# Decoder block: gated linear attention, sliding-window attention and gated convolutional FFN

A Trainium2 kernel in raw Bass, and a series of changes to it. Each change is traced through the code, then its result is given.

The sync engine streams weights as quads of four 128-row chunks into two slots of `raw`; the scalar engine writes the high part `whi` (`hi_done`), the Vector engine writes the remainder `wlo` (`lo_done`), and the tensor engine forms each product with three matmuls, counting finished quads in `quad_used`. Projection groups fill the four banks of `psA`, signalled by `proj_done` and `quad_used` and handed back through `proj_free` or `g_scaled`. Between the matmul steps, `extras(s)` on the scalar, Vector and tensor engines runs the two attentions by way of `psB`. The output projection is added into `hres` under `bank_done` and `bank_free`, `turn_u` transposes `hres` through `psB`, and runtime `Fori` loops carry the FFN. Order between engines comes from explicit semaphore counts, and so does most order between dependent instructions of one engine.

## The inputs

The reference program's inputs, by name, type and shape:

~~~text
x: float32 [1, 512, 2048]
positions: int32 [1, 512]
attn_norm: float32 [1, 2048]
w_in: float32 [1, 2048, 4368]
w_a_up: float32 [1, 16, 512]
b_a_up: float32 [1, 512]
gla_norm: float32 [1, 256]
sinks: float32 [1, 16]
w_out: float32 [1, 2048, 2048]
ffn_norm: float32 [1, 2048]
w_gate: float32 [1, 2048, 5632]
w_up: float32 [1, 2048, 5632]
conv_w: float32 [1, 3, 5632]
conv_b: float32 [1, 5632]
w_down: float32 [1, 5632, 2048]
final_norm: float32 [2048]
~~~

## The kernel

This version passes the check below. Parts that the changes do not touch are left out, as marked.

~~~python
from contextlib import ExitStack
import numpy as np
import concourse.bass as bass
from concourse import mybir
F32 = mybir.dt.float32
F32R = mybir.dt.float32r
I32 = mybir.dt.int32
U32 = mybir.dt.uint32
ALU = mybir.AluOpType
ACT = mybir.ActivationFunctionType
AX = mybir.AxisListType
P = 128
SEQ, DM = 512, 2048
TT = SEQ // P
KT = DM // P
NW = 512
QC = 4
GH, DK, DV, RANK, CH = 4, 128, 256, 16, 64
NCH = SEQ // CH
SH, KVH, HD, WIN = 16, 2, 64, 128
THETA, EPS, NEG = 10000.0, 1e-6, -1e30
DFF = 5632
FB = DFF // NW
FT = DFF // P
C_GQ, C_GK, C_GV, C_GG = 0, 512, 1024, 2048
C_GA = 3072
C_SQ = C_GA + RANK
C_SK = C_SQ + SH * HD
SMALL = RANK + 2 * KVH * HD
Q_KQ = 4
Q_REST = Q_KQ + 8
Q_OUT = 36
Q_FFN = Q_OUT + 16
Q_LOOP = Q_FFN + 8
Q_LAST = Q_LOOP + 12 * (FB - 1)
Q_END = Q_LAST + 4
S_PREP = 64
S_GLA = 72
S_KROPE = 84
S_QROPE = (97, 113)
S_SWA = 106
UNITS = KVH * TT * 4
R_ATTN, R_FFN, R_GN, R_BA, R_ALL = 0, 16, 32, 34, 38
TWO_PI = 6.283185307179586
# ... lines 45 to 47 left out
MAGIC = 12582912.0
PI_IN = 3.1415925
Y_ACT = 768
def unit_of(u):
    return u // 16, (u % 16) // 4, 4 * (u // 16) + u % 4
def loaded(q):
    return 16 * (q // 2 + 1) + 32 * min(q // 2 + 1, 2)
def build(nc, x, positions, attn_norm, w_in, w_a_up, b_a_up, gla_norm, sinks, w_out, ffn_norm,
# ... lines 56 to 58 left out
    def place(name, shape, dt=F32, at=None):
        size = 4 * int(np.prod(shape[1:]))
        off = top[0] if at is None else at
        if at is None:
            top[0] += (size + 31) // 32 * 32
        return nc.alloc_sbuf_tensor_at(name, shape, dt, offset=off), off
# ... lines 65 to 107 left out
    S, _ = place("S", [P, 2, DV])
# ... lines 109 to 126 left out
    psA = ctx.enter_context(nc.psum_tensor("psA", [P, 4, 512], F32))
    psB = ctx.enter_context(nc.psum_tensor("psB", [P, 4, 512], F32))
    ps = (psA, psB)
    def sem(name):
        return ctx.enter_context(nc.semaphore(name))
# ... lines 132 to 143 left out
    a_ready, a_turned, alow_ready = sem("a_ready"), sem("a_turned"), sem("alow_ready")
    rb_done, rb_ready = sem("rb_done"), sem("rb_ready")
    silu_scaled, conv_done = sem("silu_scaled"), sem("conv_done")
    g_scaled, hg_ready, y_act = sem("g_scaled"), sem("hg_ready"), sem("y_act")
    u_turned, u_hi, u_lo = sem("u_turned"), sem("u_hi"), sem("u_lo")
    proj_done, proj_free = sem("proj_done"), sem("proj_free")
    z_done, z_abs, z_exp, z_ln, z_min, z_la = (sem(n) for n in ("z_done", "z_abs", "z_exp", "z_ln", "z_min", "z_la"))
    bcum, e_pos, e_neg, to_last, e_last, e_dec = (sem(n) for n in ("bcum", "e_pos", "e_neg", "to_last", "e_last", "e_dec"))
# ... lines 152 to 160 left out
    mix_hi, mix_lo = sem("mix_hi"), sem("mix_lo")
    bank_done, bank_free = sem("bank_done"), sem("bank_free")
    conv_in, conv_mid, silu_done, h_hi, h_lo = (sem(n) for n in ("conv_in", "conv_mid", "silu_done", "h_hi", "h_lo"))
    gain_loaded, y_ready, stored = sem("gain_loaded"), sem("y_ready"), sem("stored")
    w_in_r = w_in.rearrange("o (c p) n -> p (o c) n", p=P)
    w_out_r = w_out.rearrange("o (c p) n -> p (o c) n", p=P)
    w_gate_r = w_gate.rearrange("o (c p) n -> p (o c) n", p=P)
    w_up_r = w_up.rearrange("o (c p) n -> p (o c) n", p=P)
    w_down_r = w_down.rearrange("o (c p) n -> p (o c) n", p=P)
    x_r = x.rearrange("o (t p) d -> p (o t) d", p=P)
    out_r = out.rearrange("o (t p) d -> p (o t) d", p=P)
    groups = [(C_GV, "v"), (C_GV + NW, "v"), (C_SQ, "sq"), (C_SQ + NW, "sq"), (C_GG, "gg"), (C_GG + NW, "gg")]
    def pf_after(G):
        return 3 + 4 * G
    def quad(t, slot, width=NW):
        return t[:, slot, 0:QC * width].rearrange("p (c n) -> p c n", c=QC)
    def proj_full(eng, G, f):
        if f < 3:
            before = 0 if isinstance(G, int) and G == 0 else 3 * G - 1
            eng.wait_ge(proj_done, before + f + 1)
        else:
            eng.wait_ge(quad_used, 4 * G + 4)
    def bank_full(eng, g, f, q_last):
        if f < 3:
            eng.wait_ge(bank_done, 3 * g + f + 1)
        else:
            eng.wait_ge(quad_used, q_last + 1)
    block = ctx.enter_context(nc.Block())
    @block.sync
    def _(sp):
        def load(q, src, slot, first=False):
            sp.lower_ap_dma(src)
            if not first:
                sp.wait_ge(lo_done, q - 1)
            sp.dma_start(quad(raw, slot), src).then_inc(raw_loaded[slot], 16)
        def load_narrow(q):
            if q >= 2:
                sp.wait_ge(lo_done, q - 1)
            dst = quad(raw, q % 2, SMALL)
            rows = w_in_r[:, QC * q:QC * q + QC, :]
            for to, col, n in ((0, C_SK, P), (P, C_GA, RANK), (P + RANK, C_SK + P, P)):
# ... lines 202 to 246 left out
    def _(pool):
        steps = [0]
        def step(ins):
            steps[0] += 1
            ins.then_inc(pool_step, 1)
            pool.wait_ge(pool_step, steps[0])
# ... lines 253 to 273 left out
        def inverse_root(n, val, res):
            pool.wait_ge(ms_ready, n + 1)
            pool.tensor_tensor(res, val, mhalf[:, 0:1], ALU.pow).then_inc(rstd_ready, 1)
# ... lines 277 to 287 left out
        def scale_silu(b):
            for j in range(4):
                pool.wait_ge(silu_done, 4 * b + j + 1)
                pool.tensor_tensor(sg[:, j, :], sg[:, j, :], rB[:, :], ALU.mult).then_inc(silu_scaled, 1)
        pool.wait_ge(rb_ready, 2)
        scale_silu(0)
        with pool.Fori(1, FB) as b:
# ... lines 295 to 304 left out
    def _(act):
        def split_hi(q, slot, n=QC * NW, used=True):
            act.wait_ge(raw_loaded[slot], loaded(q) if isinstance(q, int) else 8 * (q - slot) + 80)
            if used:
                act.wait_ge(quad_used, q - 1)
            act.activation(whi[:, slot, 0:n], raw[:, slot, 0:n], ACT.Copy).then_inc(hi_done, 1)
        def square_sum(t, n, count, j):
            if not isinstance(count, int) or count >= 2:
                act.wait_ge(sq_sum, count - 1)
            act.activation(junk[:, j, :], hres[:, t, NW * n:NW * n + NW], ACT.Square,
                           accum_out=ss[:, t, n:n + 1]).then_inc(sq_sum, 1)
        def u_split_hi(r, ft):
            act.wait_ge(u_turned, KT * r + ft + 1)
            act.activation(ahi[:, (ft, (8 + ft) % KT)[r], :], psB[:, ft % 4, :], ACT.Copy,
                           scale=pc[:, (R_ATTN, R_FFN)[r] + ft:(R_ATTN, R_FFN)[r] + ft + 1]).then_inc(u_hi, 1)
        act.wait_ge(cols_ready, 2)
        for ft in range(KT):
            u_split_hi(0, ft)
            if ft == 0:
                split_hi(0, 0, QC * SMALL, used=False)
            if ft % 4 == 0:
                act.wait_ge(x_loaded[ft // 4], 16)
            square_sum(ft % 4, ft // 4, ft, ft % 2)
            if ft == 3:
                split_hi(1, 1, QC * SMALL, used=False)
            if ft in (8, 12):
                split_hi(ft // 4, ft // 4 % 2, QC * SMALL)
        def gla_prep(h, k):
            if k == 0:
                act.wait_ge(z_done, h + 1)
                act.activation(t1[:, :], psB[:, 0, :], ACT.Abs, bias=pc[:, R_BA + h:R_BA + h + 1]).then_inc(z_abs, 1)
                act.wait_ge(z_abs, h + 1)
                act.activation(t1[:, :], t1[:, :], ACT.Exp, scale=-1.0).then_inc(z_exp, 1)
                act.wait_ge(z_exp, h + 1)
                act.activation(t1[:, :], t1[:, :], ACT.Ln, bias=1.0).then_inc(z_ln, 1)
            if k == 2:
                act.wait_ge(bcum, h + 1)
                act.activation(t1[:, :], bc[:, :], ACT.Exp, scale=1.0 / 16).then_inc(e_pos, 1)
                act.activation(t2[:, :], bc[:, :], ACT.Exp, scale=-1.0 / 16).then_inc(e_neg, 1)
                last = bc[:, :].rearrange("p (n c) -> p n c", c=CH)[:, :, CH - 1:CH].rearrange("p n c -> p (n c)")
                if h >= 2:
                    act.wait_ge(s_ready, 7 * (h - 1))
                act.activation(dec[:, h % 2, :], last, ACT.Exp, scale=1.0 / 16).then_inc(e_dec, 1)
            if k == 3:
                act.wait_ge(to_last, h + 1)
                act.activation(t3[:, :], t3[:, :], ACT.Exp, scale=1.0 / 16).then_inc(e_last, 1)
            if k == 4:
                act.wait_ge(kd_turned, h + 1)
                act.activation(kdT[:, h % 2, :, :], psB[:, 0, :].rearrange("p (t d) -> p t d", d=DK), ACT.Copy)\
                   .then_inc(kd_ready, 1)
# ... lines 355 to 360 left out
        def gla_norm_out(m):
            act.wait_ge(o_rstd, m + 1)
            act.activation(on[:, m % 2, :], psB[:, 2, 0:DV], ACT.Copy, scale=g_rs[:, m % 2:m % 2 + 1]).then_inc(o_norm, 1)
# ... lines 364 to 380 left out
        def swa_out(u):
            _, n, tile = unit_of(u)
            act.wait_ge(pv_done, u + 1)
            act.activation(sq[:, tile, P * n:P * n + P], psB[:, 3, 0:P], ACT.Copy)\
               .then_inc(so_ready, 1)
        def extras(s):
            m = s - S_GLA
            if 0 <= m < 8 * GH and m % 2 == 1:
                gla_square(m // 2)
                gla_norm_out(m // 2)
            for h in range(GH):
                if 0 <= s - (S_PREP + 8 * h) < 8:
                    gla_prep(h, s - (S_PREP + 8 * h))
            if 0 <= s - S_SWA - 2 < UNITS:
                swa_pT(s - S_SWA - 2)
            if 0 <= s - S_SWA < UNITS:
                swa_exp(s - S_SWA)
            if 0 <= s - S_SWA - 3 < UNITS:
                swa_out(s - S_SWA - 3)
        def gate_silu_part(g):
            for f in range(4 * g, 4 * g + 4):
                act.wait_ge(g_scaled, f + 1)
                act.activation(gsil[:, f % 4, :], gsil[:, f % 4, :], ACT.Silu).then_inc(gate_silu, 1)
# ... lines 404 to 412 left out
        for n, (_, kind) in enumerate(groups):
            for j in range(4):
# ... lines 415 to 417 left out
                for s in range(4 * q, 4 * q + 4):
                    if s == 4 * Q_REST + 16 * n + 15 and kind == "v":
                        for f in range(4):
                            proj_full(act, 3 + n, f)
                            act.activation(v[:, f, NW * n:NW * n + NW], psA[:, f, :], ACT.Copy, scale=rstd[:, f:f + 1])\
                               .then_inc(proj_free, 1)
                    extras(s)
        split_hi(Q_OUT, 0)
# ... lines 426 to 428 left out
        def mix_tile(m):
            kt = (8 + m) % KT
            if kt >= 8:
                act.activation(ahi[:, kt, :], sq[:, kt - 8, :], ACT.Copy).then_inc(mix_hi, 1)
            else:
                act.wait_ge(gla_mixed, kt + 1)
# ... lines 435 to 442 left out
        def h_square(n, t):
            act.wait_ge(bank_free, 4 * n + t + 1)
            act.wait_ge(sq_sum, 16 + 4 * n + t - 1)
            act.activation(junk[:, t % 2, :], hres[:, t, bass.ts(n, NW)], ACT.Square,
                           accum_out=ss[:, t, bass.ds(n, 1)]).then_inc(sq_sum, 1)
# ... lines 448 to 465 left out
        def gate_in(b, j, g):
            act.wait_ge(bank_free, 4 * g + j + 1)
            if not isinstance(b, int) or b or j >= 2:
                act.wait_ge(silu_done, 4 * b + j - 1)
            act.activation(conv[:, j % 2, :], gate[:, j % 2, :], ACT.Identity, scale=cw[:, 2, bass.ds(4 * b + j, 1)],
                           bias=cw[:, 3, bass.ds(4 * b + j, 1)]).then_inc(conv_in, 1)
        def gate_silu_out(b, j):
            act.wait_ge(conv_done, 4 * b + j + 1)
            act.activation(sg[:, j, :], conv[:, j % 2, :], ACT.Silu).then_inc(silu_done, 1)
        def gate_evac(b, g, first=False):
            if not first:
                act.wait_ge(h_lo, 4 * b)
            gate_in(b, 0, g)
            for j in range(4):
                if j < 3:
                    gate_in(b, j + 1, g)
                gate_silu_out(b, j)
        def hidden_hi(b, g):
            for j in range(4):
                act.wait_ge(bank_free, 4 * g + j + 1)
                act.activation(hT_hi[:, j, :], sg[:, j, :], ACT.Copy).then_inc(h_hi, 1)
        split_hi(Q_FFN + 4, 0)
# ... lines 488 to 504 left out
        for n in range(4):
            if n < 3:
                split_hi(Q_LAST + n + 1, (n + 1) % 2)
            if n >= 1:
                for t in range(TT):
                    act.wait_ge(bank_free, 24 * FB + 4 * (n - 1) + t + 1)
                    square_sum(t, n - 1, 32 + 4 * (n - 1) + t, t % 2)
        for t in range(TT):
            act.wait_ge(bank_free, 24 * FB + 12 + t + 1)
            square_sum(t, 3, 32 + 12 + t, t % 2)
        for t in range(TT):
# ... lines 516 to 519 left out
    def _(dve):
        setups = [0]
        def step(ins):
            setups[0] += 1
            ins.then_inc(setup_step, 1)
            dve.wait_ge(setup_step, setups[0])
        def split_lo(q, slot, n=QC * NW):
            dve.wait_ge(hi_done, q + 1)
            dve.tensor_tensor(wlo[:, slot, 0:n], raw[:, slot, 0:n], whi[:, slot, 0:n].bitcast(F32), ALU.subtract)\
               .then_inc(lo_done, 1)
        def mean_square(r, t, count, with_diag=True):
            dve.wait_ge(sq_sum, count)
            dve.tensor_reduce(ms[:, t:t + 1], ss[:, t, :], AX.X, ALU.add).then_inc(ms_step, 1)
            dve.wait_ge(ms_step, TT * r + t + 1)
            dve.tensor_scalar(ms[:, t:t + 1], ms[:, t:t + 1], 1.0 / DM, EPS, ALU.mult, ALU.add).then_inc(ms_ready, 1)
        def make_diag(r, t):
            dve.wait_ge(rstd_ready, TT * r + t + 1)
            if r:
                dve.wait_ge(rb_done, r)
            dve.tensor_scalar(diag[:, t, :], ident[:, :], rstd[:, t:t + 1], None, ALU.mult).then_inc(diag_ready, 1)
        def u_split_lo(r, ft):
            g = (R_ATTN, R_FFN)[r] + ft
            dve.wait_ge(u_hi, KT * r + ft + 1)
            to = (ft, (8 + ft) % KT)[r]
            dve.scalar_tensor_tensor(out=alo[:, to, :], in0=psB[:, ft % 4, :], scalar=pc[:, g:g + 1],
                                     in1=ahi[:, to, :].bitcast(F32), op0=ALU.mult, op1=ALU.subtract).then_inc(u_lo, 1)
        def spread_rstd(r):
            dve.wait_ge(rb_done, r + 1)
            dve.tensor_copy(rB[:, :], psB[:, 0, :]).then_inc(rb_ready, 1)
        dve.wait_ge(rows_turned, 3)
        dve.tensor_copy(pc[:, :], psA[:, 0, 0:R_ALL]).then_inc(cols_ready, 1)
        dve.tensor_copy(cw[:, :, :], psA[:, 0, 64:64 + 4 * FT].rearrange("p (a f) -> p a f", a=4)).then_inc(cols_ready, 1)
        dve.wait_ge(cols_ready, 2)
        for ft in range(KT):
            u_split_lo(0, ft)
            if ft == 0:
                split_lo(0, 0, QC * SMALL)
            if ft == 3:
                split_lo(1, 1, QC * SMALL)
            if ft in (8, 12):
                split_lo(ft // 4, ft // 4 % 2, QC * SMALL)
        split_lo(4, 0)
        for t in range(TT):
            mean_square(0, t, 12 + t + 1)
        for t in range(TT):
            make_diag(0, t)
        def gla_prep(h, k):
            kh, qh = kq[:, h, :], kq[:, 4 + h, :]
            if k == 0:
                dve.wait_ge(z_abs, h + 1)
                if h >= 1:
                    dve.wait_ge(e_neg, h)
                dve.tensor_scalar(t2[:, :], psB[:, 0, :], pc[:, R_BA + h:R_BA + h + 1], 0.0, ALU.add, ALU.min).then_inc(z_min, 1)
            if k == 1:
                dve.wait_ge(z_min, h + 1)
                dve.wait_ge(z_ln, h + 1)
                dve.tensor_tensor(t2[:, :], t2[:, :], t1[:, :], ALU.subtract).then_inc(z_la, 1)
                dve.wait_ge(z_la, h + 1)
                dve.tensor_tensor_scan(bc[:, :], keep[:, :], t2[:, :], 0.0, ALU.mult, ALU.add).then_inc(bcum, 1)
            if k == 2:
                dve.wait_ge(bcum, h + 1)
                if h >= 1:
                    dve.wait_ge(kd_turned, h)
                b3 = bc[:, :].rearrange("p (n c) -> p n c", c=CH)
                dve.tensor_tensor(t3[:, :].rearrange("p (n c) -> p n c", c=CH),
                                  b3[:, :, CH - 1:CH].broadcast_to([P, NCH, CH]), b3, ALU.subtract).then_inc(to_last, 1)
            if k == 3:
                dve.wait_ge(e_pos, h + 1)
                dve.scalar_tensor_tensor(out=qh, in0=qh, scalar=DK ** -0.5, in1=t1[:, :], op0=ALU.mult, op1=ALU.mult).then_inc(q_e, 1)
                dve.wait_ge(e_last, h + 1)
                dve.tensor_tensor(t3[:, :], t3[:, :], kh, ALU.mult).then_inc(k_d, 1)
                dve.wait_ge(e_neg, h + 1)
                dve.tensor_tensor(kh, kh, t2[:, :], ALU.mult).then_inc(k_e, 1)
# ... lines 593 to 613 left out
        def gla_ms(m):
            dve.wait_ge(o_sq, m + 1)
            if m >= 2:
                dve.wait_ge(o_rstd, m - 1)
            dve.tensor_scalar(g_ms[:, m % 2:m % 2 + 1], g_ss[:, m % 2:m % 2 + 1], 1.0 / DV, EPS, ALU.mult, ALU.add).then_inc(o_ms, 1)
# ... lines 619 to 626 left out
        def rope(src, part):
            if part == 0:
                for a in range(0, P, 64):
                    dve.tensor_tensor(rtmp[a:a + 32, :], src[a + 32:a + 64, :], sinT[a + 32:a + 64, :], ALU.mult)
                    ins = dve.tensor_tensor(rtmp[a + 32:a + 64, :], src[a:a + 32, :], sinT[a:a + 32, :], ALU.mult)
                rope_steps[0] += 1
                ins.then_inc(rope_step, 1)
                dve.wait_ge(rope_step, rope_steps[0])
            else:
                rope_steps[0] += 1
                dve.tensor_tensor(src, src, cosT[:, :], ALU.mult).then_inc(rope_step, 1)
                dve.wait_ge(rope_step, rope_steps[0])
                return dve.tensor_tensor(src, src, rtmp[:, :], ALU.add)
        def swa_max(u):
# ... lines 641 to 652 left out
            dve.scalar_tensor_tensor(out=k[:, 1, :], in0=k[:, 0, :], scalar=-HD ** -0.5, in1=nsink[:, hs],
                                     op0=ALU.mult, op1=ALU.min).then_inc(negm, 1)
            dve.wait_ge(negm, u + 1)
            dve.tensor_tensor(k[:, 2, :], sink_b[:, hs], k[:, 1, :], ALU.add).then_inc(sinkm, 1)
        def swa_norm(u):
            c0 = 0 if unit_of(u)[1] else WIN
            k = s_small[:, u % 3, :, :]
            dve.wait_ge(p_exp, 2 * u + 2)
            dve.wait_ge(sink_exp, u + 1)
            dve.tensor_tensor(k[:, 3, :], k[:, 3, :], k[:, 2, :], ALU.add).then_inc(den, 1)
            dve.wait_ge(den, u + 1)
            dve.reciprocal(k[:, 4, :], k[:, 3, :]).then_inc(rden, 1)
            dve.wait_ge(rden, u + 1)
            for e in range(2):
                ins = dve.tensor_scalar(prob[:, u % 3, e, c0:], prob[:, u % 3, e, c0:], k[:, 4, e:e + 1], None, ALU.mult)
            ins.then_inc(p_ready, 1)
        def extras(s):
            m = s - S_GLA
            if 0 <= m < 8 * GH:
                gla_state(m // 8, m % 8)
            if -1 <= m < 8 * GH - 1 and m % 2 == 1:
                gla_scores((m + 1) // 2)
            if 0 <= m < 8 * GH and m % 2 == 1:
                gla_ms(m // 2)
            if 0 <= m - 2 < 8 * GH and m % 2 == 1:
                gla_out((m - 2) // 2)
            if 0 <= s - S_SWA < UNITS:
                swa_max(s - S_SWA)
            for h in range(GH):
                if 0 <= s - (S_PREP + 8 * h) < 8:
                    gla_prep(h, s - (S_PREP + 8 * h))
            k = s - S_KROPE
            if k == 0:
                dve.wait_ge(proj_free, 1)
                dve.wait_ge(trig_ready, 2)
                rope(kraw[:, :], 0)
            if k == 1:
                ins = rope(kraw[:, :], 1)
                rope_steps[0] += 1
                ins.then_inc(rope_step, 1)
                dve.wait_ge(rope_step, rope_steps[0])
                for i in range(KVH):
                    for a in range(0, P, HD):
                        ins = dve.tensor_copy(kdup[a:a + HD, i, :], kraw[HD * i:HD * i + HD, :])
                ins.then_inc(k_ready, 1)
            for g in range(2):
                k = s - S_QROPE[g]
                if 0 <= k < 8:
                    f = 4 * g + k // 2
                    if k == 0:
                        dve.wait_ge(proj_free, pf_after(4 + g + 1))
                    if k % 2 == 0:
                        if f:
                            dve.wait_ge(q_ready, f)
                        rope(sq[:, f, :], 0)
                    else:
                        rope(sq[:, f, :], 1).then_inc(q_ready, 1)
        for m in range(2):
            proj_full(dve, 0, (1, 3)[m])
            both = psA[:, 1 + m, 0:2 * (RANK + P)].rearrange("p (t n) -> p t n", t=2)
            r = rstd[:, 2 * m:2 * m + 2].rearrange("p (t o) -> p t o", o=1)
            dve.tensor_tensor(atok[:, 2 * m:2 * m + 2, :], both[:, :, 0:RANK], r.broadcast_to([P, 2, RANK]), ALU.mult).then_inc(a_ready, 1)
            dve.tensor_tensor(sv[:, 2 * m:2 * m + 2, :], both[:, :, RANK:], r.broadcast_to([P, 2, P]), ALU.mult).then_inc(proj_free, 1)
        spread_rstd(0)
        proj_full(dve, 0, 0)
        dve.wait_ge(rb_ready, 1)
        dve.tensor_tensor(kraw[:, :], psA[:, 0, :], rB[:, :], ALU.mult).then_inc(proj_free, 1)
        split_lo(5, 1)
        dve.wait_ge(a_turned, 1)
        dve.tensor_copy(alow[:, :], psB[0:RANK, 1, :]).then_inc(alow_ready, 1)
        dve.wait_ge(small_loaded, 64)
        step(dve.tensor_scalar(ang[:, :], posb[:, :], trig_sb[:, 0:1], None, ALU.mult))
        step(dve.tensor_scalar(turns[:, :], ang[:, :], 1.0 / TWO_PI, MAGIC, ALU.mult, ALU.add))
        step(dve.tensor_scalar(turns[:, :], turns[:, :], -MAGIC, None, ALU.add))
        for part in (TP1, TP2, TP3):
            step(dve.scalar_tensor_tensor(out=ang[:, :], in0=turns[:, :], scalar=-part, in1=ang[:, :],
                                          op0=ALU.mult, op1=ALU.add))
        dve.tensor_scalar(ang[:, :], ang[:, :], PI_IN, -PI_IN, ALU.min, ALU.max).then_inc(sin_in, 1)
        dve.tensor_scalar(nsink[:, :], sink_b[:, :], -1.0, None, ALU.mult).then_inc(trig_ready, 1)
        dve.wait_ge(sin_out, 2)
# ... lines 733 to 735 left out
        with dve.Fori(0, 2) as i:
            for j in range(1, 4):
                split_lo(Q_KQ + 1 + 4 * i + j, (j + 1) % 2)
            for f in range(4):
                proj_full(dve, i + 1, f)
                dve.tensor_tensor(kq[:, bass.ds(4 * i + f, 1), :].rearrange("p a s -> p (a s)"), psA[:, f, :], rB[:, :],
                                  ALU.mult).then_inc(proj_free, 1)
            split_lo(Q_KQ + 5 + 4 * i, 1)
        def gate_scale(g, f):
            proj_full(dve, 7 + g, f)
            if g:
                dve.wait_ge(gla_mixed, f + 1)
            else:
                dve.wait_ge(o_turned, GH * TT)
            dve.tensor_tensor(gsil[:, f, :], psA[:, f, :], rB[:, :], ALU.mult).then_inc(g_scaled, 1)
        def mix_gate(f):
            dve.wait_ge(gate_silu, f + 1)
            tile = v[:, :, P * f:P * f + P]
            dve.tensor_tensor(tile, tile, gsil[:, f % 4, :].rearrange("p (t c) -> p t c", t=TT), ALU.mult).then_inc(gla_mixed, 1)
        def evacuate(n, kind, f0, f1):
            for f in range(f0, f1):
                if kind == "sq":
                    proj_full(dve, 3 + n, f)
                    dve.tensor_tensor(sq[:, 4 * (n - 2) + f, :], psA[:, f, :], rB[:, :], ALU.mult).then_inc(proj_free, 1)
                elif n == 4:
                    gate_scale(0, f)
        for n, (_, kind) in enumerate(groups):
            for j in range(4):
                q = Q_REST + 4 * n + j
                for s in range(4 * q, 4 * q + 4):
                    if 0 <= s - S_SWA - 1 < UNITS:
                        swa_norm(s - S_SWA - 1)
                    if Q_REST < q < Q_OUT - 1 and s == 4 * q:
                        split_lo(q + 1, (j + 1) % 2)
                    last = s == 4 * Q_REST + 16 * n + 15
                    if last:
                        cut = 3 if s < S_SWA else 2
                        evacuate(n, kind, 0, cut)
                    extras(s)
                    if last:
                        evacuate(n, kind, cut, 4)
        split_lo(Q_OUT, 0)
        for f in range(4):
            mix_gate(f)
        def mix_tile(m):
            kt = (8 + m) % KT
            dve.wait_ge(mix_hi, m + 1)
            if kt >= 8:
                dve.tensor_tensor(alo[:, kt, :], sq[:, kt - 8, :], ahi[:, kt, :].bitcast(F32), ALU.subtract).then_inc(mix_lo, 1)
            else:
                dve.tensor_tensor(alo[:, kt, :].rearrange("p (t c) -> p t c", t=TT), v[:, :, P * kt:P * kt + P],
                                  ahi[:, kt, :].bitcast(F32).rearrange("p (t c) -> p t c", t=TT), ALU.subtract).then_inc(mix_lo, 1)
        mix_tile(0)
        mix_tile(1)
        gate_scale(1, 0)
        gate_scale(1, 1)
        mix_tile(2)
        gate_scale(1, 2)
        gate_scale(1, 3)
        mix_tile(3)
        split_lo(Q_OUT + 1, 1)
        for m in range(4, KT):
            if m < 8:
                mix_gate(m)
            mix_tile(m)
            if m % 4 == 3:
                split_lo(Q_OUT + m // 4 + 1, (m // 4 + 1) % 2)
        def add_h(t, col, g, q_last, b):
            bank_full(dve, g, t, q_last)
            dve.tensor_tensor(hres[:, t, col], hres[:, t, col], ps[b][:, t, :], ALU.add).then_inc(bank_free, 1)
        def add_group(n):
            for t in range(TT):
                dve.wait_ge(x_back[t], 16)
                add_h(t, bass.ts(n, NW), n, Q_OUT + 4 * n + 3, 1)
        add_group(0)
        with dve.Fori(1, 3) as n:
            for j in range(4):
                split_lo(Q_OUT + 1 + 4 * n + j, (j + 1) % 2)
            add_group(n)
        for ft in range(12):
            u_split_lo(1, ft)
            if ft % 3 == 1:
                split_lo(Q_OUT + 13 + ft // 3, (1 + ft // 3) % 2)
        for t in range(TT):
            add_h(t, slice(3 * NW, DM), 3, Q_OUT + 15, 0)
        split_lo(Q_FFN + 1, 1)
        for ft in range(12, KT):
            u_split_lo(1, ft)
        for t in range(TT):
            mean_square(1, t, 16 + 12 + t + 1)
        split_lo(Q_FFN + 2, 0)
        for t in range(TT):
            make_diag(1, t)
        spread_rstd(1)
        split_lo(Q_FFN + 3, 1)
        def gate_evac(b, g, q_last):
            def scale(j):
                bank_full(dve, g, j, q_last)
                if not isinstance(b, int) or j >= 2:
                    dve.wait_ge(conv_done, 4 * b + j - 1)
                dve.tensor_tensor(gate[:, j % 2, :], psA[:, j, :], rB[:, :], ALU.mult).then_inc(bank_free, 1)
            scale(0)
            for j in range(4):
                if j < 3:
                    scale(j + 1)
                tap = bass.ds(4 * b + j, 1)
                dve.wait_ge(conv_in, 4 * b + j + 1)
                dve.scalar_tensor_tensor(out=conv[:, j % 2, 1:], in0=gate[:, j % 2, 0:SEQ - 1], scalar=cw[:, 1, tap],
                                         in1=conv[:, j % 2, 1:], op0=ALU.mult, op1=ALU.add).then_inc(conv_mid, 1)
                dve.wait_ge(conv_mid, 4 * b + j + 1)
                dve.scalar_tensor_tensor(out=conv[:, j % 2, 2:], in0=gate[:, j % 2, 0:SEQ - 2], scalar=cw[:, 0, tap],
                                         in1=conv[:, j % 2, 2:], op0=ALU.mult, op1=ALU.add).then_inc(conv_done, 1)
        def up_evac(b, g, q_last):
            def low(j):
                dve.wait_ge(h_hi, 4 * b + j + 1)
                dve.tensor_tensor(hT_lo[:, j, :], sg[:, j, :], hT_hi[:, j, :].bitcast(F32), ALU.subtract).then_inc(h_lo, 1)
            for j in range(4):
                bank_full(dve, g, j, q_last)
                dve.wait_ge(silu_scaled, 4 * b + j + 1)
                dve.tensor_tensor(sg[:, j, :], sg[:, j, :], psB[:, j, :], ALU.mult).then_inc(bank_free, 1)
                if j >= 1:
                    low(j - 1)
            low(3)
        def down_evac(n, g, q_last, b):
            for t in range(TT):
                add_h(t, slice(NW * n, NW * n + NW), g, q_last, b)
        split_lo(Q_FFN + 4, 0)
        split_lo(Q_FFN + 5, 1)
        gate_evac(0, 4, Q_FFN + 3)
# ... lines 865 to 897 left out
    def _(pe):
        def three(dst, a, b, first, last):
            pe.matmul(dst, a[0], b[0], start=first, stop=False, skip_group_check=True)
            pe.matmul(dst, a[0], b[1], start=False, stop=False, skip_group_check=True)
            return pe.matmul(dst, a[1], b[0], start=False, stop=last, skip_group_check=True)
        def weights(slot, c, a, n, width=NW):
            return tuple(quad(w, slot, width)[:, c, a:a + n] for w in (whi, wlo))
        def acts(k, a=0, n=SEQ):
            return ahi[:, k, a:a + n], alo[:, k, a:a + n]
        def feature_major(bank, slot, c, k, first, last):
            for f in range(4):
                yield f, lambda f=f: three(bank[:, f, :], weights(slot, c, P * f, P), acts(k), first, last)
        def token_major(bank, slot, c, lhs, first, last):
            for t in range(TT):
                yield t, lambda t=t: three(bank[:, t, :], lhs(t), weights(slot, c, 0, NW), first, last)
        def turn_u(r, ft):
            if ft >= 4:
                pe.wait_ge(u_lo, KT * r + ft - 3)
            if r == 0 and ft % 4 == 0:
                pe.wait_ge(x_loaded[ft // 4], 16)
            for t in range(TT):
                ins = pe.transpose(psB[:, ft % 4, P * t:P * t + P], hres[:, t, P * ft:P * ft + P], ident[:, :])
            ins.then_inc(u_turned, 1)
        def spread_rstd(r):
            pe.wait_ge(u_lo, KT * r + KT)
            pe.wait_ge(diag_ready, TT * r + TT)
            for t in range(TT):
                ins = pe.matmul(psB[:, 0, P * t:P * t + P], ones[:, :], diag[:, t, :], start=True, stop=True)
            ins.then_inc(rb_done, 1)
        pe.wait_ge(ident_ready, 2)
        for ft in range(2):
            turn_u(0, ft)
        pe.wait_ge(rows_loaded, 16 * 8)
        pe.transpose(psA[:, 0, 0:R_ALL], prow[0:R_ALL, 0, :], ident[0:R_ALL, 0:R_ALL]).then_inc(rows_turned, 1)
        for m in range(2):
            pe.transpose(psA[:, 0, 64 + 88 * m:64 + 88 * m + 88], prow[0:88, 1 + m, :], ident[0:88, 0:88]).then_inc(rows_turned, 1)
        for ft in range(2, 4):
            turn_u(0, ft)
        pe.wait_ge(cols_ready, 2)
        for k in range(KT):
            q, c = k // QC, k % QC
            if c == 0:
                pe.wait_ge(lo_done, q + 1)
            pe.wait_ge(u_lo, k + 1)
            first, last = k == 0, k == KT - 1
            ins = three(psA[:, 0, :], weights(q % 2, c, 0, P, SMALL), acts(k), first, last)
            if last:
                ins.then_inc(proj_done, 1)
            for t in range(TT):
                n = (RANK + P) * (t % 2)
                ins = three(psA[:, 1 + t // 2, n:n + RANK + P], acts(k, P * t, P), weights(q % 2, c, P, RANK + P, SMALL),
                            first and t % 2 == 0, last)
                if last and t == 1:
                    ins.then_inc(proj_done, 1)
            if c == QC - 1:
                ins.then_inc(quad_used, 1)
            if k + 4 < KT:
                turn_u(0, k + 4)
        spread_rstd(0)
        pe.wait_ge(a_ready, 2)
        for t in range(TT):
            ins = pe.matmul(psB[0:RANK, 1, P * t:P * t + P], atok[:, t, :], ident[:, :], start=True, stop=True)
        ins.then_inc(a_turned, 1)
        def group(q0, bank, kind, done, free=None, extras=None, ready=None, kts=range(KT)):
            for j in range(4):
                pe.wait_ge(lo_done, q0 + j + 1)
                for c in range(QC):
                    n = QC * j + c
                    k, first, last = kts[n], n == 0, n == KT - 1
                    if ready:
                        ready(n)
                    for f in range(4):
                        if first and free:
                            free(f)
                        if kind == "token":
                            ins = three(bank[:, f, :], acts(k, P * f, P), weights(j % 2, c, 0, NW), first, last)
                        else:
                            ins = three(bank[:, f, :], weights(j % 2, c, P * f, P), acts(k), first, last)
                        if last and f < 3:
                            ins.then_inc(done, 1)
                    if c == QC - 1:
                        ins.then_inc(quad_used, 1)
                    if extras:
                        extras(4 * (q0 + j) + c)
        def turns_before(s):
            return max(0, (s - (S_GLA + 3) + 1) // 2)
        def gla_prep(h, k, s):
            if k == 0:
                if h == 0:
                    pe.wait_ge(rb_ready, 1)
                    pe.wait_ge(alow_ready, 1)
                else:
                    pe.wait_ge(kd_ready, h)
                    if turns_before(s):
                        pe.wait_ge(o_ready, turns_before(s))
                pe.matmul(psB[:, 0, :], wau[:, DK * h:DK * h + DK], alow[:, :], start=True, stop=True).then_inc(z_done, 1)
            if k == 4:
                pe.wait_ge(k_d, h + 1)
                if turns_before(s):
                    pe.wait_ge(o_ready, turns_before(s))
                for t in range(TT):
                    ins = pe.transpose(psB[:, 0, DK * t:DK * t + DK], t3[:, P * t:P * t + P], ident[:, :])
                ins.then_inc(kd_turned, 1)
# ... lines 1001 to 1034 left out
        def gla_turn(m, s):
            pe.wait_ge(o_norm, m + 1)
            pe.wait_ge(z_min, min(GH, (s - S_PREP) // 8 + 1))
            pe.wait_ge(kd_ready, min(GH, (s - S_PREP - 4) // 8 + 1))
            if m >= 1:
                pe.wait_ge(o_ready, m)
# ... lines 1041 to 1069 left out
        def swa_pv(u):
            i, n, _ = unit_of(u)
            a = 0 if n else 1
            pe.wait_ge(pT_ready, u + 1)
            if u >= 1:
                pe.wait_ge(so_ready, u)
            for e in range(2):
                for kt in range(a, 2):
                    ins = pe.matmul(psB[HD * e:HD * e + HD, 3, 0:P],
                                    sv[:, n - 1 + kt, HD * i:HD * i + HD], pT[:, u % 2, 2 * kt + e, :],
                                    start=(kt == a), stop=(kt == 1))
            ins.then_inc(pv_done, 1)
        def extras(s):
            for h in range(GH):
                if 0 <= s - (S_PREP + 8 * h) < 8:
                    gla_prep(h, s - (S_PREP + 8 * h), s)
            m = s - S_GLA
            if 0 <= m < 8 * GH:
                gla_step(m // 8, m % 8)
            if -1 <= m < 8 * GH - 1 and m % 2 == 1:
                gla_scores((m + 1) // 2)
            if 0 <= m - 2 < 8 * GH and m % 2 == 1:
                gla_turn((m - 2) // 2, s)
            u = s - S_SWA
            if 0 <= u < UNITS:
                swa_scores(u)
            if 0 <= u - 2 < UNITS:
                swa_turn(u - 2)
            if 0 <= u - 3 < UNITS:
                swa_pv(u - 3)
        with pe.Fori(0, 2) as i:
            group(Q_KQ + 4 * i, psA, "feature", proj_done, free=lambda f: pe.wait_ge(proj_free, i * (f + 1) + 3))
        for n, (_, kind) in enumerate(groups):
            group(Q_REST + 4 * n, psA, "token" if kind == "v" else "feature", proj_done,
                  free=(lambda f: pe.wait_ge(g_scaled, f + 1)) if n == 5 else
                       (lambda f: pe.wait_ge(proj_free, pf_after(1 + n) + f + 1)), extras=extras)
        order = [(8 + n) % KT for n in range(KT)]
        pe.wait_ge(so_ready, UNITS)
        group(Q_OUT, psB, "token", bank_done, ready=lambda k: pe.wait_ge(mix_lo, k + 1), kts=order)
        with pe.Fori(1, 3) as n:
            group(Q_OUT + 4 * n, psB, "token", bank_done, free=lambda f: pe.wait_ge(bank_free, 4 * n + f - 3), kts=order)
        def turn_h(s):
            n = s - 4 * (Q_OUT + 12)
            if n == 0:
                pe.wait_ge(bank_free, 12)
            if n < 12:
                turn_u(1, n)
        pe.wait_ge(g_scaled, 8)
        group(Q_OUT + 12, psA, "token", bank_done, kts=order, extras=turn_h)
        def down(n, q, bank, b, g, free=True):
            pe.wait_ge(lo_done, q + 1)
            for c in range(QC):
                pe.wait_ge(h_lo, 4 * b + c + 1)
                for t in range(TT):
                    if c == 0:
                        pe.wait_ge(bank_free, 4 * (g - 2) + t + 1)
                    ins = three(bank[:, t, :], (hT_hi[:, c, P * t:P * t + P], hT_lo[:, c, P * t:P * t + P]),
                                weights(n % 2, c, 0, NW), c == 0, c == QC - 1)
                    if c == QC - 1 and t < 3:
                        ins.then_inc(bank_done, 1)
            ins.then_inc(quad_used, 1)
        def freed(g):
            return lambda f: pe.wait_ge(bank_free, 4 * (g - 2) + f + 1)
        def last_h(s):
            n = s - 4 * Q_FFN
            if n == 0:
                pe.wait_ge(bank_free, 16)
            if n < 4:
                turn_u(1, 12 + n)
            if n == 9:
                spread_rstd(1)
        group(Q_FFN, psA, "feature", bank_done, free=lambda f: pe.wait_ge(bank_free, 12 + f + 1),
              ready=lambda n: pe.wait_ge(u_lo, KT + n + 1), extras=last_h, kts=order)
        pe.wait_ge(rb_ready, 2)
        group(Q_FFN + 4, psB, "feature", bank_done, kts=order)
        with pe.Fori(1, FB) as b:
            q0 = Q_LOOP - 12 + 12 * b
            g0 = 6 * b
            group(q0, psA, "feature", bank_done, free=freed(g0), kts=order)
            for n in range(4):
                down(n, q0 + 4 + n, ps[1 - n % 2], b - 1, g0 + 1 + n)
            group(q0 + 8, psB, "feature", bank_done, free=freed(g0 + 5), kts=order)
        for n in range(4):
            down(n, Q_LAST + n, ps[n % 2], FB - 1, 6 * FB + n)
    ctx.close()
_INS = ["x", "positions", "attn_norm", "w_in", "w_a_up", "b_a_up", "gla_norm", "sinks", "w_out", "ffn_norm",
        "w_gate", "w_up", "conv_w", "conv_b", "w_down", "final_norm"]
def kernel(**inputs):
# ... lines 1158 to 1163 left out
    for name in _INS:
        a = _np.ascontiguousarray(inputs[name])
        arrays[f"in_{name}"] = a
        args.append(nc.dram_tensor(f"in_{name}", a.shape, _mybir.dt.from_np(a.dtype), kind="ExternalInput").ap())
# ... lines 1168 to 1172 left out
    args.append(nc.dram_tensor("trig", (P, 2), _mybir.dt.float32, kind="ExternalInput").ap())
    args.append(nc.dram_tensor("out", (1, SEQ, DM), _mybir.dt.float32, kind="ExternalOutput").ap())
# ... lines 1175 to 1178 left out
~~~

## The check

Each version is built for the chip and then run in the instruction-level simulator with its race detector on. The run must end, and the outputs must be finite and agree with the reference within bounds. A version can fail by a data race (a PSUM bank conflict among them), a semaphore race, a deadlock, NaN or inf, wrong values, a read of memory that it has not written, or a refusal by the build. The simulator fills memory that was never written with NaN and refuses most reads of bytes that still belong to an earlier tile.

## Change 1, to the kernel above

~~~diff
--- before.py
+++ after.py
@@ -752,13 +752,6 @@
             dve.wait_ge(gate_silu, f + 1)
             tile = v[:, :, P * f:P * f + P]
             dve.tensor_tensor(tile, tile, gsil[:, f % 4, :].rearrange("p (t c) -> p t c", t=TT), ALU.mult).then_inc(gla_mixed, 1)
-        def evacuate(n, kind, f0, f1):
-            for f in range(f0, f1):
-                if kind == "sq":
-                    proj_full(dve, 3 + n, f)
-                    dve.tensor_tensor(sq[:, 4 * (n - 2) + f, :], psA[:, f, :], rB[:, :], ALU.mult).then_inc(proj_free, 1)
-                elif n == 4:
-                    gate_scale(0, f)
         for n, (_, kind) in enumerate(groups):
             for j in range(4):
                 q = Q_REST + 4 * n + j
@@ -767,13 +760,14 @@
                         swa_norm(s - S_SWA - 1)
                     if Q_REST < q < Q_OUT - 1 and s == 4 * q:
                         split_lo(q + 1, (j + 1) % 2)
-                    last = s == 4 * Q_REST + 16 * n + 15
-                    if last:
-                        cut = 3 if s < S_SWA else 2
-                        evacuate(n, kind, 0, cut)
+                    if s == 4 * Q_REST + 16 * n + 15:
+                        for f in range(4):
+                            if kind == "sq":
+                                proj_full(dve, 3 + n, f)
+                                dve.tensor_tensor(sq[:, 4 * (n - 2) + f, :], psA[:, f, :], rB[:, :], ALU.mult).then_inc(proj_free, 1)
+                            elif n == 4:
+                                gate_scale(0, f)
                     extras(s)
-                    if last:
-                        evacuate(n, kind, cut, 4)
         split_lo(Q_OUT, 0)
         for f in range(4):
             mix_gate(f)
@@ -1110,11 +1104,10 @@
             group(Q_OUT + 4 * n, psB, "token", bank_done, free=lambda f: pe.wait_ge(bank_free, 4 * n + f - 3), kts=order)
         def turn_h(s):
             n = s - 4 * (Q_OUT + 12)
-            if n == 0:
-                pe.wait_ge(bank_free, 12)
             if n < 12:
                 turn_u(1, n)
         pe.wait_ge(g_scaled, 8)
+        pe.wait_ge(bank_free, 12)
         group(Q_OUT + 12, psA, "token", bank_done, kts=order, extras=turn_h)
         def down(n, q, bank, b, g, free=True):
             pe.wait_ge(lo_done, q + 1)
~~~

The change inlines `evacuate` so that the Vector engine empties all four `psA` banks before `extras(s)`, and moves the tensor engine's `bank_free` wait for 12 from `turn_h` to before the group. Two things are to be checked: whether the `proj_full` waits for every bank are met by tensor-engine work preceding its own `extras(s)`, and whether `bank_free` reaches 12 without any work from group `Q_OUT + 12`.

In `group` the last step is `j = 3`, `c = 3`. Its four calls of `three` follow one another: `f` 0 to 2 carry `then_inc(done, 1)`, the matmul of `f = 3` carries `then_inc(quad_used, 1)`, and only then does `extras(4 * (q0 + j) + c)` run. `free` runs only when `first` holds, so no wait stands between the four banks. The kernel above already waits for banks 0 and 1 ahead of `extras(s)`; from there the tensor engine reaches bank 3 unaided. The `o_turned` wait of `gate_scale(0, f)` already applied at `f = 0`. All four waits are met.

`bank_free` gets four increments from `add_group(0)` and four from each trip of `dve.Fori(1, 3)`, 12 in all. The last ones need `bank_done` 9 and `quad_used` 48, which the group on quads 44 to 47 supplies. Group `Q_OUT + 12` opens with `lo_done` 49, and the 12 matmuls that used to precede the wait carry no increment. Nothing on the way to 12 was fed by them, and the wait still precedes every `turn_u(1, n)`.

Verdict: it passes the check.

Result: the version passed the check.

## Change 2, on top of change 1

~~~diff
--- before.py
+++ after.py
@@ -176,8 +176,7 @@
         return t[:, slot, 0:QC * width].rearrange("p (c n) -> p c n", c=QC)
     def proj_full(eng, G, f):
         if f < 3:
-            before = 0 if isinstance(G, int) and G == 0 else 3 * G - 1
-            eng.wait_ge(proj_done, before + f + 1)
+            eng.wait_ge(proj_done, 2 + 3 * (G - 1) + f + 1)
         else:
             eng.wait_ge(quad_used, 4 * G + 4)
     def bank_full(eng, g, f, q_last):
@@ -317,11 +316,10 @@
             act.wait_ge(u_turned, KT * r + ft + 1)
             act.activation(ahi[:, (ft, (8 + ft) % KT)[r], :], psB[:, ft % 4, :], ACT.Copy,
                            scale=pc[:, (R_ATTN, R_FFN)[r] + ft:(R_ATTN, R_FFN)[r] + ft + 1]).then_inc(u_hi, 1)
+        split_hi(0, 0, QC * SMALL, used=False)
         act.wait_ge(cols_ready, 2)
         for ft in range(KT):
             u_split_hi(0, ft)
-            if ft == 0:
-                split_hi(0, 0, QC * SMALL, used=False)
             if ft % 4 == 0:
                 act.wait_ge(x_loaded[ft // 4], 16)
             square_sum(ft % 4, ft // 4, ft, ft % 2)
@@ -544,16 +542,17 @@
             dve.scalar_tensor_tensor(out=alo[:, to, :], in0=psB[:, ft % 4, :], scalar=pc[:, g:g + 1],
                                      in1=ahi[:, to, :].bitcast(F32), op0=ALU.mult, op1=ALU.subtract).then_inc(u_lo, 1)
         def spread_rstd(r):
+            for t in range(TT):
+                make_diag(r, t)
             dve.wait_ge(rb_done, r + 1)
             dve.tensor_copy(rB[:, :], psB[:, 0, :]).then_inc(rb_ready, 1)
         dve.wait_ge(rows_turned, 3)
         dve.tensor_copy(pc[:, :], psA[:, 0, 0:R_ALL]).then_inc(cols_ready, 1)
         dve.tensor_copy(cw[:, :, :], psA[:, 0, 64:64 + 4 * FT].rearrange("p (a f) -> p a f", a=4)).then_inc(cols_ready, 1)
+        split_lo(0, 0, QC * SMALL)
         dve.wait_ge(cols_ready, 2)
         for ft in range(KT):
             u_split_lo(0, ft)
-            if ft == 0:
-                split_lo(0, 0, QC * SMALL)
             if ft == 3:
                 split_lo(1, 1, QC * SMALL)
             if ft in (8, 12):
@@ -561,8 +560,7 @@
         split_lo(4, 0)
         for t in range(TT):
             mean_square(0, t, 12 + t + 1)
-        for t in range(TT):
-            make_diag(0, t)
+        spread_rstd(0)
         def gla_prep(h, k):
             kh, qh = kq[:, h, :], kq[:, 4 + h, :]
             if k == 0:
@@ -707,16 +705,15 @@
                         rope(sq[:, f, :], 0)
                     else:
                         rope(sq[:, f, :], 1).then_inc(q_ready, 1)
+        proj_full(dve, 0, 0)
+        dve.wait_ge(rb_ready, 1)
+        dve.tensor_tensor(kraw[:, :], psA[:, 0, :], rB[:, :], ALU.mult).then_inc(proj_free, 1)
         for m in range(2):
             proj_full(dve, 0, (1, 3)[m])
             both = psA[:, 1 + m, 0:2 * (RANK + P)].rearrange("p (t n) -> p t n", t=2)
             r = rstd[:, 2 * m:2 * m + 2].rearrange("p (t o) -> p t o", o=1)
             dve.tensor_tensor(atok[:, 2 * m:2 * m + 2, :], both[:, :, 0:RANK], r.broadcast_to([P, 2, RANK]), ALU.mult).then_inc(a_ready, 1)
             dve.tensor_tensor(sv[:, 2 * m:2 * m + 2, :], both[:, :, RANK:], r.broadcast_to([P, 2, P]), ALU.mult).then_inc(proj_free, 1)
-        spread_rstd(0)
-        proj_full(dve, 0, 0)
-        dve.wait_ge(rb_ready, 1)
-        dve.tensor_tensor(kraw[:, :], psA[:, 0, :], rB[:, :], ALU.mult).then_inc(proj_free, 1)
         split_lo(5, 1)
         dve.wait_ge(a_turned, 1)
         dve.tensor_copy(alow[:, :], psB[0:RANK, 1, :]).then_inc(alow_ready, 1)
@@ -818,8 +815,6 @@
         for t in range(TT):
             mean_square(1, t, 16 + 12 + t + 1)
         split_lo(Q_FFN + 2, 0)
-        for t in range(TT):
-            make_diag(1, t)
         spread_rstd(1)
         split_lo(Q_FFN + 3, 1)
         def gate_evac(b, g, q_last):
@@ -919,13 +914,11 @@
                 ins = pe.matmul(psB[:, 0, P * t:P * t + P], ones[:, :], diag[:, t, :], start=True, stop=True)
             ins.then_inc(rb_done, 1)
         pe.wait_ge(ident_ready, 2)
-        for ft in range(2):
-            turn_u(0, ft)
         pe.wait_ge(rows_loaded, 16 * 8)
         pe.transpose(psA[:, 0, 0:R_ALL], prow[0:R_ALL, 0, :], ident[0:R_ALL, 0:R_ALL]).then_inc(rows_turned, 1)
         for m in range(2):
             pe.transpose(psA[:, 0, 64 + 88 * m:64 + 88 * m + 88], prow[0:88, 1 + m, :], ident[0:88, 0:88]).then_inc(rows_turned, 1)
-        for ft in range(2, 4):
+        for ft in range(4):
             turn_u(0, ft)
         pe.wait_ge(cols_ready, 2)
         for k in range(KT):
@@ -1092,7 +1085,7 @@
             if 0 <= u - 3 < UNITS:
                 swa_pv(u - 3)
         with pe.Fori(0, 2) as i:
-            group(Q_KQ + 4 * i, psA, "feature", proj_done, free=lambda f: pe.wait_ge(proj_free, i * (f + 1) + 3))
+            group(Q_KQ + 4 * i, psA, "feature", proj_done, free=lambda f: pe.wait_ge(proj_free, 4 * i + min(f + 1, 3)))
         for n, (_, kind) in enumerate(groups):
             group(Q_REST + 4 * n, psA, "token" if kind == "v" else "feature", proj_done,
                   free=(lambda f: pe.wait_ge(g_scaled, f + 1)) if n == 5 else
~~~

The change simplifies `proj_full`, moves `make_diag` into `spread_rstd`, evacuates `kraw` first, and reorders early splits, transposes and `proj_free` thresholds. Two things are to be checked: whether the `kraw` read of `psA` bank 0 is ordered after its last matmul under the new `proj_full(dve, 0, 0)` threshold, and whether each `proj_free` threshold in the `Q_KQ` loop implies that its bank has been evacuated.

With `G = 0` and `f = 0` the new expression is 2 - 3 + 0 + 1 = 0, so `proj_full(dve, 0, 0)` holds nothing back; with `f = 1` it asks for 1, which bank 0 supplies. Ahead of both reads, however, the Vector engine now runs `spread_rstd(0)` with `dve.wait_ge(rb_done, r + 1)`. The tensor engine raises `rb_done` by a matmul issued after the whole `KT` loop, and the Trainium skill's TensorE page states that matmuls complete in program order. Count 1 therefore means that banks 0 to 2 are final. The tensor engine gets there on `lo_done` 4, `u_lo` 16 and `diag_ready` 4, all issued earlier by the Vector engine.

`proj_free` now counts `kraw` (bank 0) as 1 and the `sv` writes (banks 1 and 2) as 2 and 3. At `i = 0` the thresholds are 1, 2, 3, 3, and group 0 never used bank 3. The evacuations at `i = 0` raise 4 to 7. At `i = 1` the thresholds are 5, 6, 7, 7, none below its bank's count, and they need only matmuls of `i = 0`.

Verdict: it passes the check.

Result: the version passed the check.

## Change 3, on top of change 2

~~~diff
--- before.py
+++ after.py
@@ -176,7 +176,8 @@
         return t[:, slot, 0:QC * width].rearrange("p (c n) -> p c n", c=QC)
     def proj_full(eng, G, f):
         if f < 3:
-            eng.wait_ge(proj_done, 2 + 3 * (G - 1) + f + 1)
+            before = 0 if isinstance(G, int) and G == 0 else 3 * G - 1
+            eng.wait_ge(proj_done, before + f + 1)
         else:
             eng.wait_ge(quad_used, 4 * G + 4)
     def bank_full(eng, g, f, q_last):
@@ -1097,10 +1098,11 @@
             group(Q_OUT + 4 * n, psB, "token", bank_done, free=lambda f: pe.wait_ge(bank_free, 4 * n + f - 3), kts=order)
         def turn_h(s):
             n = s - 4 * (Q_OUT + 12)
+            if n == 0:
+                pe.wait_ge(bank_free, 12)
             if n < 12:
                 turn_u(1, n)
         pe.wait_ge(g_scaled, 8)
-        pe.wait_ge(bank_free, 12)
         group(Q_OUT + 12, psA, "token", bank_done, kts=order, extras=turn_h)
         def down(n, q, bank, b, g, free=True):
             pe.wait_ge(lo_done, q + 1)
~~~

The change gives `proj_full` a separate case for group 0 again and returns the `bank_free` wait for 12 to the first call of `turn_h`. Two things are to be checked: whether the `proj_done` thresholds match the increments of group 0 and of the runtime-indexed groups, and whether the first `turn_u(1, n)` write to `psB` follows the Vector engine's last read in `add_group`.

Group 0 raises `proj_done` twice: by its last `three` into `psA[:, 0, :]`, and at `last and t == 1`, which closes bank 1. With `G` equal to 0, `before` is 0, so `proj_full(dve, 0, 0)` asks for 1 and `proj_full(dve, 0, 1)` for 2, while bank 2 goes by `quad_used` 4. Each later group adds three. In the Vector engine's `Fori`, `G` is `i + 1`, a runtime expression and no `int`, so `before` is 3 * G - 1, that is 2 and then 5. The thresholds 3 to 5 and 6 to 8 are the counts that groups 1 and 2 raise.

`turn_h` subtracts 192 from `s`, so `n` is 0 after the first step of group `Q_OUT + 12`. The 12 matmuls of that step write only `psA`, which `g_scaled` 8 released. Then `pe.wait_ge(bank_free, 12)` precedes `turn_u(1, 0)`. Three passes of `add_group` raise four each, and the twelfth is the read of bank 3 at `n = 2`. They need `bank_done` 9 and `quad_used` 48, both from the preceding group, so the wait ends and every `add_group` read of `psB` lies before the transpose.

Verdict: it passes the check.

Result: the version passed the check.

## Change 4, to the kernel above

~~~diff
--- before.py
+++ after.py
@@ -1110,11 +1110,10 @@
             group(Q_OUT + 4 * n, psB, "token", bank_done, free=lambda f: pe.wait_ge(bank_free, 4 * n + f - 3), kts=order)
         def turn_h(s):
             n = s - 4 * (Q_OUT + 12)
-            if n == 0:
-                pe.wait_ge(bank_free, 12)
             if n < 12:
                 turn_u(1, n)
         pe.wait_ge(g_scaled, 8)
+        pe.wait_ge(bank_free, 12)
         group(Q_OUT + 12, psA, "token", bank_done, kts=order, extras=turn_h)
         def down(n, q, bank, b, g, free=True):
             pe.wait_ge(lo_done, q + 1)
~~~

The change moves the tensor engine's `bank_free` wait for 12 out of `turn_h` to just before group `Q_OUT + 12`. Two things are to be checked: whether the Vector engine can bring `bank_free` to 12 with nothing from that group issued, and whether every `turn_u(1, n)` in the group still follows the `add_group` reads of `psB` and updates of `hres`.

`add_group(n)` raises `bank_free` four times, and the Vector engine runs it for `n` 0, 1 and 2. At `n = 2` it first splits quads 45 to 48, then needs `bank_done` 7 to 9 and `quad_used` 48. The tensor engine's group on quads 44 to 47 ends with exactly those counts. `split_hi(48)` asks for `quad_used` 47, raised by quad 46 of the same group. Group `Q_OUT + 12` itself begins with `lo_done` 49, so it always needed that last split. The 12 matmuls that stood between that wait and the old place of the `bank_free` wait belong to its first step and carry neither `done` nor `quad_used`. The count reaches 12 without them.

`turn_u(1, n)` for `n` 0 to 3 has no wait of its own and writes `psB` banks 0 to 3. The wait for 12 now precedes the whole group, hence all twelve turns, and follows the `add_group(2)` read of each bank. The turns read `hres` columns 0 to 1535, which are the three 512-column blocks that those twelve additions updated. Turns 4 to 11 keep their `u_lo` waits of 17 to 24 for reuse of the banks.

Verdict: it passes the check.

Result: the version passed the check.

## Change 5, on top of change 1

~~~diff
--- before.py
+++ after.py
@@ -1107,7 +1107,6 @@
             if n < 12:
                 turn_u(1, n)
         pe.wait_ge(g_scaled, 8)
-        pe.wait_ge(bank_free, 12)
         group(Q_OUT + 12, psA, "token", bank_done, kts=order, extras=turn_h)
         def down(n, q, bank, b, g, free=True):
             pe.wait_ge(lo_done, q + 1)
~~~

The change removes the tensor engine's `bank_free` wait for 12 ahead of group `Q_OUT + 12`. Two things are to be checked: whether the first four `turn_u(1, n)` transposes into `psB` are ordered after `add_group(2)` has read those banks, and whether the `hres` columns that `turn_u` reads are ordered after the `add_h` writes to them.

`turn_u(r, ft)` has two waits: `u_lo` when `ft >= 4`, and `x_loaded` when `r == 0` and `ft % 4 == 0`. With `r = 1` the first four calls have none. They write `psB` banks 0 to 3. The Vector engine's last reads of those banks before them are the `add_h` calls of `add_group(2)`, which raise `bank_free` to 9 through 12. The tensor engine has waited for `bank_free` 8 in its last `Fori` trip and for `lo_done` 49 ahead of quad 48. The Vector engine issues `split_lo` for quads 45 to 48 and only then `add_group(2)`, so `lo_done` 49 comes from the instruction just ahead of the bank 0 read.

No count therefore orders `turn_u(1, 0)` after that read. The Trainium skill's PSUM page says that a tensor-engine write and a Vector read in one bank and quadrant at the same time collide. The transpose into `psB[:, 0, ...]` races with `add_h`.

In `hres`, turns 0 to 7 read columns 0 to 1023, covered by `bank_free` 8. Turns 8 to 11 wait for `u_lo` 21 to 24, from instructions queued behind `add_group(2)`. The `psB` conflict is the fault.

Verdict: it fails with a data race.

Result: the version failed with a data race.

~~~text
PsumBankConflict: PSUM bank conflict (core 0): PE WRITE(psB) and the earlier DVE READ(psB) both use PSUM bank 4, partitions 0-31, and nothing orders them: the earlier instruction is DVE instruction #651 and engine PE is only synchronized with DVE instructions through #650. Two engines may not access one 2048-byte PSUM bank within the same 32-partition quadrant at the same time, reads included and whether or not their bytes overlap (here partitions 0-127 on DVE and 0-127 on PE): the bank is one single-ported RAM per partition and the hardware does not arbitrate. On trn2 the NEFF runs to completion and NRT reports TRAINIUM_NC_ERROR_TYPE_PSUM_COLLISION (NRT_EXEC_COMPLETED_WITH_ERR, code 1004), a colliding read can return corrupted data and a colliding Activation or DVE write is mostly dropped; measured for every pairing of a PE write, an Activation read or write and a DVE read or write in one block, clean across quadrants and across banks. Order the two with a semaphore wait, or put them on different banks. (neuron-cc's scheduler fences such pairs, in a pass concourse does not run; Tile serializes the accesses to each PSUM bank.)
[cut]
~~~

## Change 6, on top of change 1

~~~diff
--- before.py
+++ after.py
@@ -752,6 +752,13 @@
             dve.wait_ge(gate_silu, f + 1)
             tile = v[:, :, P * f:P * f + P]
             dve.tensor_tensor(tile, tile, gsil[:, f % 4, :].rearrange("p (t c) -> p t c", t=TT), ALU.mult).then_inc(gla_mixed, 1)
+        def evacuate(n, kind, f0, f1):
+            for f in range(f0, f1):
+                if kind == "sq":
+                    proj_full(dve, 3 + n, f)
+                    dve.tensor_tensor(sq[:, 4 * (n - 2) + f, :], psA[:, f, :], rB[:, :], ALU.mult).then_inc(proj_free, 1)
+                elif n == 4:
+                    gate_scale(0, f)
         for n, (_, kind) in enumerate(groups):
             for j in range(4):
                 q = Q_REST + 4 * n + j
@@ -1104,10 +1111,11 @@
             group(Q_OUT + 4 * n, psB, "token", bank_done, free=lambda f: pe.wait_ge(bank_free, 4 * n + f - 3), kts=order)
         def turn_h(s):
             n = s - 4 * (Q_OUT + 12)
+            if n == 0:
+                pe.wait_ge(bank_free, 12)
             if n < 12:
                 turn_u(1, n)
         pe.wait_ge(g_scaled, 8)
-        pe.wait_ge(bank_free, 12)
         group(Q_OUT + 12, psA, "token", bank_done, kts=order, extras=turn_h)
         def down(n, q, bank, b, g, free=True):
             pe.wait_ge(lo_done, q + 1)
~~~

The change defines `evacuate` again beside the inlined evacuation loop, without calling it, and returns the `bank_free` wait for 12 to the first call of `turn_h`. Two things are to be checked: whether the first `turn_u(1, n)` write to `psB` follows the `add_group` reads of those banks, and whether each `psA` bank is still evacuated exactly once for `proj_free` and `g_scaled`.

`turn_h` computes `n` as `s` minus 192, so its first call has `n` equal to 0. The four banks of that first step have been written in `psA` by then, after `g_scaled` 8; that group has not touched `psB`. `pe.wait_ge(bank_free, 12)` then stands ahead of `turn_u(1, 0)`. `add_group` for `n` 0, 1 and 2 raises `bank_free` four times each, and each increment sits on the instruction that reads `ps[b][:, t, :]`. Count 12 covers the last `add_group` read of all four `psB` banks. It needs `bank_done` 9 and `quad_used` 48, which the preceding group raised, so the wait ends.

`evacuate` is defined, but no line calls it, so it issues no instruction. The inlined loop issues instructions at `s` 95, 111 and 127. At the first two it raises `proj_free` 20 to 23 and 24 to 27, which are the values that `free` asks for in groups `n = 3` and `n = 4`. At 127, `gate_scale(0, f)` raises `g_scaled` 1 to 4, the thresholds of group `n = 5`. The later `gate_scale(1, f)` calls raise 5 to 8, which `pe.wait_ge(g_scaled, 8)` expects. Each bank is emptied once.

Verdict: it passes the check.

Result: the version passed the check.

## Change 7, on top of change 2

~~~diff
--- before.py
+++ after.py
@@ -815,6 +815,8 @@
         for t in range(TT):
             mean_square(1, t, 16 + 12 + t + 1)
         split_lo(Q_FFN + 2, 0)
+        for t in range(TT):
+            make_diag(1, t)
         spread_rstd(1)
         split_lo(Q_FFN + 3, 1)
         def gate_evac(b, g, q_last):
@@ -914,6 +916,8 @@
                 ins = pe.matmul(psB[:, 0, P * t:P * t + P], ones[:, :], diag[:, t, :], start=True, stop=True)
             ins.then_inc(rb_done, 1)
         pe.wait_ge(ident_ready, 2)
+        for ft in range(2):
+            turn_u(0, ft)
         pe.wait_ge(rows_loaded, 16 * 8)
         pe.transpose(psA[:, 0, 0:R_ALL], prow[0:R_ALL, 0, :], ident[0:R_ALL, 0:R_ALL]).then_inc(rows_turned, 1)
         for m in range(2):
~~~

The change adds a `make_diag(1, t)` loop before `spread_rstd(1)` and a two-step `turn_u(0, ft)` loop before the `rows_loaded` wait, keeping the existing calls. Two things are to be checked: whether each `u_turned` count still names the `psB` bank that its reader takes, and whether every `diag` write is ordered against the `spread_rstd(1)` matmuls that `diag_ready` releases.

The tensor engine now issues `turn_u(0, 0)` and `turn_u(0, 1)`, the three `prow` transposes, and then `turn_u(0, ft)` for `ft` 0 to 3. Each turn adds one to `u_turned` and writes `psB[:, ft % 4, ...]`; for `ft` below 4 none waits for `u_lo`. Ahead of its first `u_split_hi` the scalar engine waits for `cols_ready` 2, which reaches back through `rows_turned` 3 to the `prow` transposes. `u_split_hi(0, 0)` then asks for `u_turned` 1, which the first `turn_u(0, 0)` has raised.

The second `turn_u(0, 0)` comes after the `prow` transposes and no count orders it against that reader. It writes `psB` bank 0 while the scalar engine may be reading it, which the Trainium skill's PSUM page lists as a collision in hardware. The counts are also two ahead: `u_split_hi(0, 2)` asks for 3, which the repeated turn of bank 0 raises before bank 2 is written.

In `diag`, the added loop brings `diag_ready` to 8 and releases the `spread_rstd(1)` matmuls. `make_diag(1, t)` then writes `diag` again after a `rb_done` wait of only 1. That second fault lies in the FFN, far behind the first `psB` read.

Verdict: it fails with a data race.

Result: the version failed with a data race.

~~~text
PsumBankConflict: PSUM bank conflict (core 0): Activation READ(psB) and the earlier PE WRITE(psB) both use PSUM bank 4, partitions 0-31, and nothing orders them: the earlier instruction is PE instruction #15 and engine Activation is only synchronized with PE instructions through #11. Two engines may not access one 2048-byte PSUM bank within the same 32-partition quadrant at the same time, reads included and whether or not their bytes overlap (here partitions 0-127 on PE and 0-127 on Activation): the bank is one single-ported RAM per partition and the hardware does not arbitrate. On trn2 the NEFF runs to completion and NRT reports TRAINIUM_NC_ERROR_TYPE_PSUM_COLLISION (NRT_EXEC_COMPLETED_WITH_ERR, code 1004), a colliding read can return corrupted data and a colliding Activation or DVE write is mostly dropped; measured for every pairing of a PE write, an Activation read or write and a DVE read or write in one block, clean across quadrants and across banks. Order the two with a semaphore wait, or put them on different banks. (neuron-cc's scheduler fences such pairs, in a pass concourse does not run; Tile serializes the accesses to each PSUM bank.)
[cut]
~~~

## Change 8, on top of change 2

~~~diff
--- before.py
+++ after.py
@@ -749,6 +749,13 @@
             dve.wait_ge(gate_silu, f + 1)
             tile = v[:, :, P * f:P * f + P]
             dve.tensor_tensor(tile, tile, gsil[:, f % 4, :].rearrange("p (t c) -> p t c", t=TT), ALU.mult).then_inc(gla_mixed, 1)
+        def evacuate(n, kind, f0, f1):
+            for f in range(f0, f1):
+                if kind == "sq":
+                    proj_full(dve, 3 + n, f)
+                    dve.tensor_tensor(sq[:, 4 * (n - 2) + f, :], psA[:, f, :], rB[:, :], ALU.mult).then_inc(proj_free, 1)
+                elif n == 4:
+                    gate_scale(0, f)
         for n, (_, kind) in enumerate(groups):
             for j in range(4):
                 q = Q_REST + 4 * n + j
@@ -757,14 +764,13 @@
                         swa_norm(s - S_SWA - 1)
                     if Q_REST < q < Q_OUT - 1 and s == 4 * q:
                         split_lo(q + 1, (j + 1) % 2)
-                    if s == 4 * Q_REST + 16 * n + 15:
-                        for f in range(4):
-                            if kind == "sq":
-                                proj_full(dve, 3 + n, f)
-                                dve.tensor_tensor(sq[:, 4 * (n - 2) + f, :], psA[:, f, :], rB[:, :], ALU.mult).then_inc(proj_free, 1)
-                            elif n == 4:
-                                gate_scale(0, f)
+                    last = s == 4 * Q_REST + 16 * n + 15
+                    if last:
+                        cut = 3 if s < S_SWA else 2
+                        evacuate(n, kind, 0, cut)
                     extras(s)
+                    if last:
+                        evacuate(n, kind, cut, 4)
         split_lo(Q_OUT, 0)
         for f in range(4):
             mix_gate(f)
~~~

The change brings back `evacuate` and splits the Vector engine's evacuation at `cut`, so that the last one or two `psA` banks are emptied after `extras(s)`. Two things are to be checked: whether `extras(s)` can finish on the Vector engine while those banks are still held, and whether `proj_free` and `g_scaled` still count the banks in the order in which `group` waits for them.

The last steps of groups `n` 2 to 4 are `s` 95, 111 and 127. `cut` is 3 at 95, below `S_SWA` = 106, and 2 at the others, so bank 3, then banks 2 and 3, stay full during `extras(s)`. In `group` the matmuls that finish all four banks, with their `proj_done` and `quad_used` increments, precede the tensor engine's `extras(s)`. In the printed lines that engine asks for the withheld counts only in `free` of the following group, after `extras(s)`. On the Vector engine the rope steps that wait for `proj_free` start at 84, 97 and 113, none of the three. The `sq` tiles held back are 3, then 6 and 7; `rope` takes tile 3 from step 103 and tile 6 from step 117. So `extras(s)` does not need the held banks.

`evacuate` still visits `f` in ascending order. Group `n = 2` raises `proj_free` 20 to 22, then 23; `n = 3` raises 24 and 25, then 26 and 27. `free` asks for 20 to 23 and 24 to 27, bank by bank. At 127 `g_scaled` goes to 2 and then 4, matching `f + 1` in group `n = 5`. No bank is rewritten before its read.

Verdict: it passes the check.

Result: the version passed the check.
